# A change to a kernel

A Trainium2 kernel in raw Bass. Each change is traced through the code before it is run; then its result is given, and at the end why.

## The inputs

From the reference program:

~~~python
D_MODEL = 1024
BATCH = 1
SEQ = 256
DEPTH = 2
GRID_W = 64
N_EVEN = (DEPTH + 1) // 2
N_ODD = DEPTH // 2
D_FF = 4 * D_MODEL
NORM_EPS = 1e-6
SSD_HEAD_DIM = 64
SSD_WIDTH = D_MODEL
SSD_HEADS = SSD_WIDTH // SSD_HEAD_DIM
SSD_GROUPS = 2
SSD_STATE = 128
SSD_CONV = 5
SSD_CHUNK = 128
SSD_CONV_CH = SSD_WIDTH + 2 * SSD_GROUPS * SSD_STATE
NA_HEAD_DIM = 64
NA_WIDTH = D_MODEL
NA_HEADS = NA_WIDTH // NA_HEAD_DIM
NA_KH_MAX = 8
NA_KW = 16
AB_IN = SSD_WIDTH + SSD_CONV_CH + 2 * SSD_HEADS + 3 * NA_WIDTH
AB_MIX = SSD_WIDTH + NA_WIDTH
ML_HEADS = 8
ML_DV = 2 * D_MODEL // ML_HEADS
ML_DK = ML_DV // 2
ML_CHUNK = 128
ML_WIDTH = ML_HEADS * ML_DV
ML_QK = ML_HEADS * ML_DK
ML_IN = 2 * ML_QK + 2 * ML_WIDTH + 4 * ML_HEADS
_first_inputs = first_inputs
_narrow_inputs = first_inputs
DEPTH_2 = 1
N_MEM = 256
BRANCH_W = D_MODEL // 2
N_BRANCH = 3
MIX_W = N_BRANCH * BRANCH_W
FOX_HD = 64
FOX_HEADS = BRANCH_W // FOX_HD
FOX_W = FOX_HEADS * FOX_HD
Q_BLOCK = 128
S5_W = BRANCH_W
def setup_inputs(seed=0):
    out = dict(first_inputs(seed))
    for name, value in second_inputs(seed + 1).items():
        if name != "x":
            out[name + "_2"] = value
    return out
def setup_inputs(seed=0):
    import zlib
    import numpy as np
    out = dict(_drawn_inputs(seed))
    spreads = {}
    factors = {'norm_mix_2': 5.436,
     'fox_qnorm_2': 8.0,
     'fox_knorm_2': 8.0,
     's5_a_re_2': 64.0,
     's5_a_im_2': 49.024,
     's5_b_re_2': 64.0,
     's5_b_im_2': 64.0,
     's5_c_re_2': 64.0,
     's5_c_im_2': 64.0,
     's5_log_dt_2': 52.608,
     's5_b_glu_2': 64.0,
     'hg_onorm_2': 8.0,
     'norm_x_2': 8.0,
     'norm_mem_2': 8.0,
     'x_qnorm_2': 8.0,
     'x_knorm_2': 8.0,
     'norm_ffn_2': 16.251}
    for name, (base, spread) in spreads.items():
        noise = np.random.default_rng([zlib.crc32(name.encode()), seed]).standard_normal(out[name].shape)
        drawn = base * np.exp(spread * noise) if base else spread * noise
        out[name] = jnp.asarray(drawn.astype(out[name].dtype))
    for name, factor in factors.items():
        out[name] = (out[name] * factor).astype(out[name].dtype)
    return out
~~~

## The kernel

This version passes the check below. Parts that the changes do not touch are left out, as marked.

~~~python
from contextlib import ExitStack
import numpy as np
import concourse.bass as bass
from concourse import mybir
F32 = mybir.dt.float32
BF16 = mybir.dt.bfloat16
F32R = mybir.dt.float32r
I32 = mybir.dt.int32
ALU = mybir.AluOpType
ACT = mybir.ActivationFunctionType
AX = mybir.AxisListType.X
P = 128
TOK = 256
TT = TOK // P
D = 1024
KD = D // P
CK = 4
CN = 512
# ... lines 19 to 22 left out
EPS = 1e-6
# ... lines 24 to 27 left out
MH, MDK, MDV = 8, 128, 256
FOXH = 8
HGH = 4
S5T = 16
FF2T = 22
# ... lines 33 to 35 left out
def groups(kind, c0, c1):
# ... lines 37 to 56 left out
    ("glu", "s5_w_glu_2", 0, 4, groups("feat", 0, 512)),
    ("xv", "xv_2", 0, KD, groups("tok", 0, D)),
    ("fox_out", "w_branch_2", 0, 4, groups("tok", 0, D)),
    ("s5_out", "w_branch_2", 0, 4, groups("tok", 0, D)),
    ("hg_out", "w_branch_2", 0, 4, groups("tok", 0, D)),
    ("mix_out", "w_out_2", 0, KD, groups("tok", 0, D)),
    ("xq", "xq_2", 0, KD, groups("feat", 0, D)),
    ("xo", "xo_2", 0, KD, groups("tok", 0, D)),
    ("gate_up", "w_gate_up_2", 0, KD,
     [("feat", [256 * j, 256 * j + P, FF2T * P + 256 * j, FF2T * P + 256 * j + P]) for j in range(FF2T // 2)]),
    ("swi_down", "w_down_2", 0, FF2T, groups("tok", 0, D)),
# ... lines 68 to 72 left out
    at = 0
    for other, places in GUESTS.items():
        if other == name:
            return GUEST_GROUPS[at:at + len(places)]
        at += len(places)
    return []
# ... lines 79 to 85 stand in the diff
    own = [(kind, i, j, at) for i, (kind, at) in enumerate(grps) for j in range(len(chunks_of(kt)))]
    if name in ORDER:
        own = [next(e for e in own if e[1:3] == place) for place in ORDER[name]]
    after = dict(zip(GUESTS.get(name, []), guest_groups(name)))
# ... lines 90 to 101 left out
        for kind, _, j, cols in stream_of(name):
# ... lines 103 to 134 left out
def pack_masks():
# ... lines 136 to 139 left out
    up, lo = np.where(f >= p, zero, full), np.where(f <= p, zero, full)
    ident = np.where(f == p, one, np.uint16(0))
# ... lines 142 to 175 left out
    at, where = 0, {}
# ... lines 177 to 187 left out
    for j, at in enumerate((0, 64, 32, 96)):
# ... lines 189 to 202 left out
    at, where = 0, {}
# ... lines 204 to 208 left out
    def __init__(self, sem, before):
        self.sem, self.before = sem, before
    def at(self, n):
        return self.sem, self.before + n
class Steps:
    def __init__(self, eng, sem):
        self.eng, self.sem, self.n = eng, sem, 0
# ... lines 216 to 218 left out
    def wait(self):
        self.eng.wait_ge(self.sem, self.n)
class Arena:
    def __init__(self, tensor):
        self.t, self.at, self.size = tensor, 0, tensor.shape[1]
    def rest(self, n):
        self.at = n
# ... lines 226 to 239 left out
class Operand:
    def __init__(self, f, hi, lo, made=None):
        self.f, self.hi, self.lo, self.made = f, hi, lo, made
    def hi_tile(self, f, at=slice(None)):
        return self.hi[:, f, at]
    def lo_tile(self, f, at=slice(None)):
        return self.lo[:, f, at]
class Joined:
    def __init__(self, first, n, second):
        self.first, self.n, self.second = first, n, second
    def made(self, f):
        return self.first.made(f) if f < self.n else self.second.made(f - self.n)
    def hi_tile(self, f, at=slice(None)):
        return self.first.hi_tile(f, at) if f < self.n else self.second.hi_tile(f - self.n, at)
    def lo_tile(self, f, at=slice(None)):
        return self.first.lo_tile(f, at) if f < self.n else self.second.lo_tile(f - self.n, at)
def operand(k, at, tiles, hi_at):
    view = lambda t, c: t[:, c:c + tiles * TOK].rearrange("p (a b) -> p a b", b=TOK)
    return Operand(view(k.arena.t, at), view(k.arena_lo, hi_at), view(k.arena_lo, at))
class Core:
    def __init__(self, nc, ctx, params, consts, narrow_shape, where_p, where_c):
        self.nc, self.ctx = nc, ctx
        sb = lambda name, shape, dt=F32: ctx.enter_context(nc.sbuf_tensor(name, shape, dt))
        self.x = sb("x_res", [P, TT, D])
        self.par_all = sb("par", [P, params])
        self.con_all = sb("con", [P, consts])
# ... lines 266 to 270 left out
        self.h_hi = sb("h_hi", [P, KD, TOK], F32R)
# ... lines 272 to 274 left out
        at = -(-nc.sbuf_base // 32) * 32
# ... lines 276 to 283 left out
        self.hT, self.h_lo = views["hT"], views["hT_lo"]
# ... lines 285 to 297 left out
        self.ps = ctx.enter_context(nc.psum_tensor("ps", [P, 8, 512], F32))
        self.where_p, self.where_c = where_p, where_c
        self.sems, self.raised = {}, {}
        self.groups = 0
        self.chunks = 0
        self.act_groups = [0]
        self.dve_groups = [0]
        self.loaded = [self.sem(f"chunk_loaded{i}") for i in range(RING)]
        self.chunk_used = self.sem("chunk_used")
        self.act_took = self.sem("act_took_group")
        self.dve_took = self.sem("dve_took_group")
        self.stage_done = self.sem("stage_done")
        self.params_in, self.inputs_in = self.sem("params_in"), self.sem("inputs_in")
    def sem(self, name):
        return self.ctx.enter_context(self.nc.semaphore(name))
# ... lines 313 to 318 left out
    def par(self, name):
        at, n = self.where_p[name]
        return self.par_all[:, at:at + n]
    def con(self, name):
        at, n = self.where_c[name]
        return self.con_all[:, at:at + n]
class Stage:
    def __init__(self, k):
        self.k = k
    def tensor(self, pe):
        pass
    def scalar(self, act, st):
        pass
    def vector(self, dve, st):
        pass
# ... lines 334 to 338 left out
    for _ in range(3):
# ... lines 340 to 347 left out
    def scalar(self, act, st):
        act.wait_ge(self.k.params_in, 16)
        st(act.activation(self.k.cond[:, :], self.k.par("c"), ACT.Silu))
    def vector(self, dve, st):
        st(dve.memset(self.k.ones[:, :], 1.0))
class Inputs(Stage):
    def tensor(self, pe):
        pe.wait_ge(self.k.inputs_in, 64)
    def scalar(self, act, st):
        act.wait_ge(self.k.inputs_in, 64)
    def vector(self, dve, st):
        k = self.k
        dve.wait_ge(k.inputs_in, 64)
        st(dve.tensor_copy(k.sel[:, :], k.con("sel")))
class Norm(Stage):
    def __init__(self, k, src, nf, dst, scale, bias, xh, small):
        super().__init__(k)
        self.src, self.nf, self.dst, self.scale, self.bias = src, nf, dst, scale, bias
        self.xh, self.small = xh, small
# ... lines 367 to 389 left out
    def vector(self, dve, st):
# ... lines 391 to 394 left out
        for t in range(TT):
            dve.tensor_scalar(self.xh[:, t, :], self.src[:, t, :], s[:, 4 + t:5 + t], None,
                              ALU.mult).then_inc(m["xh"].sem, 1)
        self.take_out(dve, 1)
    def tensor(self, pe):
        k, m = self.k, self.m
        pe.wait_ge(*m["xh"].at(TT))
        for f in range(self.nf):
            for t in range(TT):
                at = (f % 2) * TOK + t * P
                last = pe.transpose(k.ps[:, 4 + f // 2, at:at + P], self.xh[:, t, f * P:(f + 1) * P],
                                    k.con("ident"))
            if f % 2:
                last.then_inc(m["turned"].sem, 1)
class TurnIn(Stage):
    m = {}
    def __init__(self, k, src, nf, hi, lo, scale, ready, bank=4):
        super().__init__(k)
        self.src, self.nf, self.hi, self.lo, self.scale, self.ready, self.bank = src, nf, hi, lo, scale, ready, bank
        marks = {n: k.mark(n, nf // 2) for n in ("turned_in", "turned_hi", "turned_lo")}
        self.m = {**self.m, **marks}
    def made(self, f):
        return [self.m["turned_hi"].at(f // 2 + 1), self.m["turned_lo"].at(f // 2 + 1)]
    def turn(self, pe):
        for j in range(self.nf // 2):
            for wait in self.ready(j):
                pe.wait_ge(*wait)
            for f in (2 * j, 2 * j + 1):
                for t in range(TT):
                    at = (f % 2) * TOK + t * P
                    last = pe.transpose(self.k.ps[:, self.bank + j, at:at + P], self.src[:, t, f * P:(f + 1) * P],
                                        self.k.con("ident"))
            last.then_inc(self.m["turned_in"].sem, 1)
    def take_hi(self, act):
        for j in range(self.nf // 2):
            act.wait_ge(*self.m["turned_in"].at(j + 1))
# ... lines 431 to 436 left out
            ins.then_inc(self.m["turned_hi"].sem, 1)
    def take_lo(self, dve):
        for j in range(self.nf // 2):
            dve.wait_ge(*self.m["turned_hi"].at(j + 1))
            bank = self.k.ps[:, self.bank + j, :].rearrange("p (a b) -> p a b", a=2)
            if self.scale is None:
                at = slice(2 * j, 2 * j + 2)
                ins = dve.tensor_tensor(self.lo[:, at, :], bank, self.hi[:, at, :].bitcast(F32), ALU.subtract)
            else:
                for f in (2 * j, 2 * j + 1):
                    ins = dve.scalar_tensor_tensor(self.lo[:, f, :], bank[:, f % 2, :], self.scale(f),
                                                   self.hi[:, f, :].bitcast(F32), ALU.mult, ALU.subtract)
            ins.then_inc(self.m["turned_lo"].sem, 1)
    def tensor(self, pe):
        self.turn(pe)
    def scalar(self, act, st):
# ... lines 453 to 486 stand in the diff
        super().__init__(k)
        self.name, self.lead = name, lead
        self.is_split = is_split
        self.act_after, self.dve_after = act_after, dve_after
        self.src, self.act_out, self.dve_out, self.guest = src, act_out, dve_out, guest
        _, _, _, self.kt, groups = next(p for p in PRODUCTS if p[0] == name)
        self.kinds = [kind for kind, _ in groups if not is_guest(kind)]
        self.nchunks = len(chunks_of(self.kt))
        self.first_group, self.first_own = k.groups, len(k.split_chunk)
# ... lines 496 to 498 left out
        for kind, i, j, _ in stream_of(name):
# ... lines 500 to 513 left out
        for _ in self.kinds:
# ... lines 515 to 518 left out
    def wait_source(self, pe, f):
        k = self.k
        if self.src.made:
            for wait in self.src.made(f):
# ... lines 523 to 537 left out
    def tensor(self, pe):
        k, src = self.k, self.src
# ... lines 540 to 542 left out
        for e, (c, i, j) in enumerate(self.own):
            kind, g, s, bank = self.kinds[i], self.first_group + i, self.first_own + e, self.pair(i)
            if j == 0 and g >= 2:
                if k.act_groups[g - 1]:
                    pe.wait_ge(k.act_took, k.act_groups[g - 1])
# ... lines 548 to 613 left out
        _, i, j = self.own[e]
# ... lines 615 to 634 left out
        for n, _ in self.guests_after.get(e, []):
# ... lines 636 to 672 left out
        _, i, j = self.own[e]
# ... lines 674 to 680 left out
        bank = self.pair(i) + (self.act_out is not None)
# ... lines 682 to 699 left out
class Chain(Stage):
    def __init__(self, k, *stages):
        super().__init__(k)
        self.stages, self.name = stages, stages[0].name
    def tensor(self, pe):
        for stage in self.stages:
            yield from stage.tensor(pe)
    def scalar(self, act, st):
        for stage in self.stages:
            yield from stage.scalar(act, st)
    def vector(self, dve, st):
        for stage in self.stages:
            yield from stage.vector(dve, st)
class Woven(Stage):
    def __init__(self, k, main, *guests):
        super().__init__(k)
        self.main, self.guests = main, guests
    def run(self, main, parts):
        for q, _ in enumerate(main):
# ... lines 719 to 723 left out
    def tensor(self, pe):
        return self.run(self.main.tensor(pe), [(g.on("pe", g.stage.tensor, pe), due) for g, due in self.guests])
    def scalar(self, act, st):
        return self.run(self.main.scalar(act, st),
                        [(g.on("act", g.stage.scalar, act, st), due) for g, due in self.guests])
    def vector(self, dve, st):
        return self.run(self.main.vector(dve, st),
                        [(g.on("dve", g.stage.vector, dve, st), due) for g, due in self.guests])
    def gpsimd(self, pool, st):
        self.main.gpsimd(pool, st)
        for g, _ in self.guests:
            g.stage.gpsimd(pool, st)
class Progress:
    def __init__(self, steps):
        self.steps, self.n = steps, 0
# ... lines 739 to 743 left out
def paced(parts, to_the_end=False):
# ... lines 745 to 754 left out
    def __init__(self, stage):
        self.stage, self.parts = stage, {}
# ... lines 757 to 761 left out
    def __init__(self, k, parts):
        super().__init__(k)
        self.parts = parts
    def tensor(self, pe):
        k = self.k
        for bank, rows, c in self.parts:
# ... lines 768 to 771 left out
    def __init__(self, k, y, gain, junk, small):
        super().__init__(k)
        self.y, self.gain, self.junk, self.small = y, gain, junk, small
        self.m = {"sq": k.mark("sums_of_squares", 2), "gain": k.mark("gain_laid_out", 1)}
    def tensor(self, pe):
        for f in range(KD):
            mm = pe.matmul(self.k.ps[:, 4 + f // 4, (f % 4) * P:(f % 4 + 1) * P],
                           self.gain[:, f:f + 1].broadcast_to([P, P]), self.k.con("ident"), start=True, stop=True)
        mm.then_inc(self.m["gain"].sem, 1)
    def scalar(self, act, st):
        for t in range(TT):
            act.activation(self.junk[:, t, :], self.y[:, t, :], ACT.Square,
                           accum_out=self.small[:, t:t + 1]).then_inc(self.m["sq"].sem, 1)
# ... lines 785 to 819 left out
        layer, part, half = n // 12, n % 12 // 2, n % 2
        at = slice(4 * half, 4 * half + 4)
        dst, b = mods[layer][:, part, at], k.par(f"ada_b{layer}{part}")[:, at]
# ... lines 823 to 826 left out
        norm = k.par(f"norm{layer}{2 * (part // 3) + (part % 3 == 2)}")[:, at]
# ... lines 828 to 832 left out
        dst = u[:, 4 * i:4 * i + 2, :]
# ... lines 834 to 837 left out
        dst = u[:, 4 * i + 2:4 * i + 4, :]
# ... lines 839 to 845 left out
    def __init__(self, k, src, nf, dst, scale=None):
        super().__init__(k)
        self.src, self.nf, self.dst, self.scale = src, nf, dst, scale
        self.turned = k.mark("bank_turned", nf // 2)
# ... lines 850 to 875 left out
    def scalar(self, act, st):
        self.take_out(act, 0)
    def vector(self, dve, st):
        self.take_out(dve, 1)
class Attention(Stage):
    def __init__(self, k, heads, w, q, keys, v, out, buf, table=None, lead=None):
        super().__init__(k)
        self.heads, self.w, self.q, self.keys, self.v, self.out = heads, w, q, keys, v, out
        self.table, self.lead = table, lead
        self.pm = buf.take(2, TT, TOK)
        self.pt = buf.take(2, 2, TOK)
        self.sb = buf.take(2, TT, TOK) if table else None
        self.small = buf.take(3, TT, 16)
# ... lines 889 to 978 left out
    def __init__(self, k, xp):
        super().__init__(k)
        self.xp = xp
    def vector(self, dve, st):
        st(dve.memset(self.xp[:, :, 0:2], 0.0))
        st(dve.memset(self.xp[:, :, TOK + 2:TOK + 4], 0.0))
def in0_stage(k, xp, xc, zs, qT, kT, v, z_in, guest):
    first = k.groups
    def xbc_act(act, st, i, bank):
        at = 4 * ((i + 2) % 3)
        return act.activation(xp[:, at:at + 2, 2:2 + TOK], bank.rearrange("p (a b) -> p a b", a=2), ACT.Identity)
    def xbc_dve(dve, st, i, bank):
        at = 4 * ((i + 2) % 3)
# ... lines 992 to 1014 left out
    st(act.activation(a, a, ACT.Exp, scale=-1.0))
# ... lines 1016 to 1021 left out
        self.tmp, self.e, self.first = tmp, e, in0.first_group
# ... lines 1023 to 1029 left out
        for _ in range(6):
# ... lines 1031 to 1036 left out
        for _ in range(6):
# ... lines 1038 to 1045 left out
        for _ in range(12):
            yield
        for half in range(2):
# ... lines 1049 to 1123 left out
        for half in range(2):
# ... lines 1125 to 1172 left out
        for at in (32, 96):
# ... lines 1174 to 1216 left out
        def take(p):
            dve.wait_ge(*m["head_out"].at(2 * p + 2))
            dve.scalar_tensor_tensor(self.xc[:, p, :], self.xc[:, p, :], k.par("d_skip")[:, p:p + 1],
                                     k.ps[:, 6, 0:TOK], ALU.mult, ALU.add).then_inc(m["head_taken"].sem, 1)
# ... lines 1221 to 1232 left out
        self.first, self.guests, self.z_in = in0.first_group, k.guests, z_in
        self.xc, self.zs, self.zs_r, self.xc_r, self.rows = xc, zs, zs_r, xc_r, rows
        self.m = {n: k.mark(n, c) for n, c in (
            ("gated", 2), ("squared", 2), ("squares_summed", 1), ("squares_taken", 1), ("ssd_scaled", KD), ("ssd_hi", KD), ("ssd_lo", KD))}
    def made(self, f):
        return [self.m["ssd_hi"].at(f + 1), self.m["ssd_lo"].at(f + 1)]
# ... lines 1239 to 1294 left out
    def __init__(self, na):
        super().__init__(na.k)
        self.na = na
    def scalar(self, act, st):
        self.na.first_tables(act)
# ... lines 1300 to 1302 left out
        self.q, self.keys, self.v, self.table, self.dram = q, keys, v, table, bias
        self.sb, self.pt, self.small, self.hi, self.lo, self.ssd, self.norm = sb, pt, small, hi, lo, ssd, norm
# ... lines 1305 to 1308 left out
    def made(self, f):
        return [self.m["heads_hi"].at(f + 1), self.m["heads_lo"].at(f + 1)]
# ... lines 1311 to 1430 left out
        for _ in range(3):
# ... lines 1432 to 1458 left out
        ig, fg, ln, lf, b, a, mm = (tmp[0:64, j, :] for j in range(7))
# ... lines 1460 to 1481 left out
        for at in (0, 32):
# ... lines 1483 to 1489 left out
        self.qT, self.kT, self.v, self.o, self.sel, self.gate = qT, kT, v, o, sel, gate
        self.h, self.e, self.sc, self.small, self.junk = h, e, sc, small, junk
        self.hi, self.lo, self.first, self.guests, self.o_in = hi, lo, first, guests, o_in
# ... lines 1493 to 1500 left out
    def made(self, f):
        return [self.m["ml_hi"].at(f + 1), self.m["ml_lo"].at(f + 1)]
    def hi_tile(self, f, at=slice(None)):
        return self.hi[f // 4 % 2][:, f // 8 * 4 + f % 4, at]
    def lo_tile(self, f, at=slice(None)):
# ... lines 1506 to 1671 left out
    ar = k.arena
    ar.rest(base)
    at_q = ar.at
    qT, kT = ar.take(8, TOK), ar.take(8, TOK)
    at_o = ar.at
# ... lines 1677 to 1679 left out
    at = ar.at
# ... lines 1681 to 1688 left out
    hi = [k.arena_lo[:, at_q + n * 8 * TOK:at_q + (n + 1) * 8 * TOK].rearrange("p (f c) -> p f c", c=TOK)
          for n in range(2)]
    lo = k.arena_lo[:, at_v:at_v + TT * MH * (MDV + 2)].rearrange("p (t a c) -> p t a c", t=TT, a=MH // 2)
# ... lines 1692 to 1696 left out
        def vector(self, dve, st):
            for t in range(TT):
                st(dve.memset(v[:, t, :, MDV:MDV + 2], 1.0))
            ident = k.con("ident")
            st(dve.tensor_tensor(sel, ident[:, 0:64], ident[:, 64:P], ALU.add))
# ... lines 1702 to 1746 left out
    def __init__(self, k, y, heads, w, factor, sq, small, extra=None):
        super().__init__(k)
        self.y, self.heads, self.w, self.factor, self.extra = y, heads, w, factor, extra
        self.sq, self.small = sq, small
# ... lines 1751 to 1773 left out
    def __init__(self, k, tmp, negc):
        super().__init__(k)
        self.tmp, self.negc = tmp, negc
        self.m = {n: k.mark(n, 1) for n in ("forget_biased", "forget_log_in", "forget_summed")}
    def tensor(self, pe):
        for _ in range(3):
            yield
# ... lines 1781 to 1801 left out
    def __init__(self, k, v, bb, spread, bT, mag, turns):
        super().__init__(k)
        self.v, self.bb, self.spread, self.bT, self.mag, self.turns = v, bb, spread, bT, mag, turns
        self.m = {"phase": k.mark("s5_phase", 2), "exp": k.mark("s5_exp", 2), "sin": k.mark("s5_sin", 2),
                  "spread": k.mark("s5_spread", 4), "turned": k.mark("s5_turned", 2), "taken": k.mark("s5_taken", 2)}
# ... lines 1807 to 2213 left out
    def __init__(self, k, qk, sq, small, qkT, in2, hgrn):
        super().__init__(k)
        self.qk, self.sq, self.small, self.qkT, self.first, self.hgrn = qk, sq, small, qkT, in2, hgrn
        self.m = {n: k.mark(n, c) for n, c in (("fox_squares", TT), ("fox_rates", 1), ("fox_scaled", TT),
                                               ("fox_turned", 4), ("fox_qk", 4))}
# ... lines 2219 to 2283 left out
    def made(self, f):
        return [self.m["heads_hi"].at(f + 1), self.m["heads_lo"].at(f + 1)]
# ... lines 2286 to 2379 left out
def in2_stage(k, fqk, fv, suT, hqT, fT, hi, hg, gl):
# ... lines 2381 to 2389 left out
    def act_after(act, st, i):
        if i == 2:
            act.wait_ge(k.dve_took, k.dve_groups[first + 3])
            st(act.activation(hqT[:, 2:4, :], hqT[:, 2:4, :], ACT.Silu))
        if i == 7:
            act.wait_ge(k.dve_took, k.dve_groups[first + 8])
# ... lines 2396 to 2399 left out
class Gates(Stage):
    def __init__(self, k, gl):
        super().__init__(k)
        self.gl, self.opened = gl, k.mark("gates_opened", 3)
    def tensor(self, pe):
        for _ in range(3):
            yield
    def vector(self, dve, st):
        for _ in range(3):
            yield
    def scalar(self, act, st):
        for n in range(3):
            at = slice(n * D, (n + 1) * D)
            act.activation(self.gl[:, :, at], self.gl[:, :, at], ACT.Sigmoid).then_inc(self.opened.sem, 1)
            yield
class DveProduct(Product):
    def __init__(self, k, name, src, take, lead=()):
        super().__init__(k, name, src, None, None, lead=lead)
        self.take = take
# ... lines 2419 to 2421 left out
def add_to_x(k):
    def take(dve, st, i, banks):
        at = slice(i * CN, (i + 1) * CN)
        return dve.tensor_tensor(k.x[:, :, at], k.x[:, :, at], banks, ALU.add)
    return take
def branch(k, name, src, gl, n, gates):
    def take(dve, st, i, banks):
        dve.wait_ge(*gates.opened.at(n + 1))
        at = slice(n * D + i * CN, n * D + (i + 1) * CN)
        if n == 0:
            return dve.tensor_tensor(gl[:, :, at], gl[:, :, at], banks, ALU.mult)
        st(dve.tensor_tensor(gl[:, :, at], gl[:, :, at], banks, ALU.mult))
        st.wait()
# ... lines 2435 to 2440 stand in the diff
        self.rows, self.junk, self.small, self.mem, self.hgrn = rows, junk, small, mem, hgrn
        self.m = {n: k.mark(n, c) for n, c in (("mem_loaded", 16), ("mem_squares", 1), ("mem_scaled", TT))}
    def tensor(self, pe):
        for _ in range(3):
            yield
# ... lines 2446 to 2470 left out
class HgNorm(Stage):
    def __init__(self, k, o, gate, junk, small, hi, lo, mem_turn):
        super().__init__(k)
        self.o, self.gate, self.junk, self.small, self.hi, self.lo, self.mem_turn = o, gate, junk, small, hi, lo, mem_turn
        self.m = {n: k.mark(n, c) for n, c in (("hgn_squares", 1), ("hgn_gated", 1), ("hgn_turned", 2),
                                               ("hgn_hi", 2), ("hgn_lo", 2))}
    def made(self, f):
        return [self.m["hgn_hi"].at(f // 2 + 1), self.m["hgn_lo"].at(f // 2 + 1)]
    def tensor(self, pe):
# ... lines 2480 to 2483 left out
        pe.wait_ge(*self.mem_turn.m["turned_lo"].at(4))
        for j in range(2):
            for f in (2 * j, 2 * j + 1):
                for t in range(TT):
                    at = (f % 2) * TOK + t * P
                    last = pe.transpose(k.ps[:, 4 + j, at:at + P], self.o[:, t, f * P:(f + 1) * P], k.con("ident"))
            last.then_inc(m["hgn_turned"].sem, 1)
# ... lines 2491 to 2530 left out
    def __init__(self, k, gate, z, z_hi, z_lo, hi, lo, glu_in):
        super().__init__(k)
        self.gate, self.z, self.z_hi, self.z_lo, self.hi, self.lo, self.glu_in = gate, z, z_hi, z_lo, hi, lo, glu_in
        self.m = {n: k.mark(n, 1) for n in ("glu_whole", "glu_product", "glu_hi", "glu_lo")}
    def made(self, f):
        return [self.m["glu_hi"].at(1), self.m["glu_lo"].at(1)]
    def tensor(self, pe):
        for _ in range(4):
            yield
# ... lines 2540 to 2558 left out
class KeyNorm(Stage):
    def __init__(self, k, rows, junk, small, kT, mem_turn, hg_norm):
        super().__init__(k)
        self.rows, self.junk, self.small, self.kT, self.mem_turn, self.hg_norm = rows, junk, small, kT, mem_turn, hg_norm
        self.m = {n: k.mark(n, c) for n, c in (("key_squares", 1), ("key_scaled", 1), ("key_turned", 4), ("key_in", 4))}
    def follow(self, keys, branch):
        self.keys, self.freed = keys.first_group, branch.first_own + len(branch.own)
    def tensor(self, pe):
# ... lines 2567 to 2570 left out
        pe.wait_ge(*self.mem_turn.m["turned_lo"].at(4))
        pe.wait_ge(*self.hg_norm.m["hgn_lo"].at(2))
        for j in range(4):
            for f in (2 * j, 2 * j + 1):
                for t in range(TT):
                    at = (f % 2) * TOK + t * P
                    last = pe.transpose(k.ps[:, 4 + j, at:at + P], self.rows[:, t, f * P:(f + 1) * P], k.con("ident"))
            last.then_inc(m["key_turned"].sem, 1)
        yield
        yield
    def scalar(self, act, st):
        k, m = self.k, self.m
        act.wait_ge(k.dve_took, k.dve_groups[self.keys + 2])
        for n in range(8):
            t, h = n // 4, n % 4
            ins = act.activation(self.junk[:, n % 4, :], self.rows[:, t, h * 256:(h + 1) * 256], ACT.Square,
                                 accum_out=self.small[:, 0, n:n + 1])
# ... lines 2588 to 2596 left out
    def take(self, eng, parity):
        k, m = self.k, self.m
        eng.wait_ge(k.chunk_used, self.freed)
        for j in range(parity, 4, 2):
            eng.wait_ge(*m["key_turned"].at(j + 1))
            for f in (2 * j, 2 * j + 1):
                src, gain = k.ps[:, 4 + j, (f % 2) * TOK:(f % 2 + 1) * TOK], k.par("x_knorm")[:, f % 2:f % 2 + 1]
# ... lines 2604 to 2607 left out
            ins.then_inc(m["key_in"].sem, 1)
    def vector(self, dve, st):
# ... lines 2610 to 2612 left out
        dve.wait_ge(k.act_took, k.act_groups[self.keys + 2])
# ... lines 2614 to 2619 left out
            if n < 7:
                st(ins)
        ins.then_inc(m["key_scaled"].sem, 1)
        yield
        yield
# ... lines 2625 to 2632 stand in the diff
                                               ("probs_in", 4), ("shares_in", 4), ("probs_turned", 4), ("probs_taken", 4),
                                               ("heads_out", 4), ("heads_hi", 4), ("heads_lo", 4))}
    def follow(self, queries, values):
        self.first, self.values = queries.first_group, values.first_group
    def made(self, f):
        return [self.m["heads_hi"].at(f // 2 + 1), self.m["heads_lo"].at(f // 2 + 1)]
    def act_out(self, act, st, i, bank):
        b = bank.rearrange("p (a b) -> p a b", a=2)
        st(act.activation(self.sqT[:, 4 * i:4 * i + 2, :], b, ACT.Square))
        for f in range(2):
            ins = act.activation(self.qT[:, 4 * i + f, :], b[:, f, :], ACT.Identity,
                                 scale=self.k.par("x_qnorm")[:, f:f + 1])
# ... lines 2645 to 2647 left out
    def dve_out(self, dve, st, i, bank):
# ... lines 2649 to 2657 left out
    def tensor(self, pe):
        k, m = self.k, self.m
        def sums(g):
            pe.wait_ge(k.act_took, k.act_groups[self.first + g + 1])
            pe.wait_ge(k.dve_took, k.dve_groups[self.first + g + 1])
            if g == 0:
                pe.wait_ge(*self.key_norm.m["key_in"].at(4))
# ... lines 2665 to 2681 left out
        def turn(h):
# ... lines 2683 to 2690 left out
            last.then_inc(m["probs_turned"].sem, 1)
        def values(h):
# ... lines 2693 to 2695 left out
            else:
                pe.wait_ge(k.act_took, k.act_groups[self.values + 2])
                pe.wait_ge(k.dve_took, k.dve_groups[self.values + 2])
# ... lines 2699 to 2716 left out
    def scalar(self, act, st):
# ... lines 2718 to 2726 left out
        def taken(h):
# ... lines 2728 to 2730 left out
            act.activation(self.pt[:, h % 2, :, :], k.ps[:, 6, :].rearrange("p (s n) -> p s n", s=2),
                           ACT.Identity).then_inc(m["probs_taken"].sem, 1)
        def high(h):
            act.wait_ge(*m["heads_out"].at(h + 1))
            act.activation(self.hi[:, 2 * h:2 * h + 2, :], k.ps[:, 7, :].rearrange("p (a b) -> p a b", a=2),
                           ACT.Identity).then_inc(m["heads_hi"].sem, 1)
# ... lines 2737 to 2746 left out
            yield
    def vector(self, dve, st):
        k, m, s = self.k, self.m, self.small
        def rates(g):
# ... lines 2751 to 2757 stand in the diff
        def maxima(h):
            dve.wait_ge(*m["scores_in"].at(h + 1))
            st(dve.tensor_reduce(s[:, 3, :, h], k.ps[:, 4 + h % 2, :].rearrange("p (t n) -> p t n", t=TT), AX, ALU.max))
            st.wait()
# ... lines 2762 to 2774 left out
        def low(h):
            at = slice(2 * h, 2 * h + 2)
            dve.wait_ge(*m["heads_hi"].at(h + 1))
            dve.tensor_tensor(self.lo[:, at, :], k.ps[:, 7, :].rearrange("p (a b) -> p a b", a=2),
                              self.hi[:, at, :].bitcast(F32), ALU.subtract).then_inc(m["heads_lo"].sem, 1)
# ... lines 2780 to 2791 left out
def block2_stages(k, base, small, mem, s5):
# ... lines 2793 to 2798 left out
    at_hi = ar.at
    hi, hg = ar.take(TT, 512), ar.take(TT, 512)
    at_gl = ar.at
    gl = ar.take(TT, 3 * D)
# ... lines 2803 to 2808 left out
    xh = ar.take(TT, D)
# ... lines 2810 to 2839 left out
    stages = [
# ... lines 2841 to 2848 left out
    junk = region(k, work + 4 * TOK * 4).take(TT * HGH, P)
# ... lines 2850 to 2854 left out
    keys = Product(k, "xk", mem_src, *to_rows(xk), lead=(mem_turn,))
# ... lines 2856 to 2875 left out
    def glu_act_after(act, st, i):
        act.wait_ge(k.dve_took, k.dve_groups[glu_first + 1])
        act.activation(s5T[:, 2:4, :], s5T[:, 2:4, :], ACT.Sigmoid).then_inc(glu_in.sem, 1)
    glu = Product(k, "glu", zo, glu_act, glu_dve, glu_act_after, None)
    glu_tail = GluTail(k, s5T, z, zo.hi, zo.lo, view(at_su + 4 * TOK, True), view(at_su, True), glu_in)
    values = Product(k, "xv", mem_src, *to_rows(xv), is_split=True)
    kT = region(k, at_fqk).take(KD, TOK)
    key_norm = KeyNorm(k, xk, junk4, small[:, 48:80].rearrange("p (a b) -> p a b", a=4), kT, mem_turn, hg_norm)
    gates = Gates(k, gl)
    fox_out = branch(k, "fox_out", Operand(None, fox.hi, fox.lo, fox.made), gl, 0, gates)
# ... lines 2886 to 2929 stand in the diff
    ar = k.arena
    small, mods = ar.take(1, 96)[:, 0, :], [ar.take(6, KD) for _ in range(2)]
    base = ar.at
    stages = [Setup(k)]
# ... lines 2934 to 2942 left out
    qT, kT, v = ar.take(KD, TOK), ar.take(KD, TOK), ar.take(TT, D)
# ... lines 2944 to 2957 left out
    xh = region(k, at_c).take(TT, D)
# ... lines 2959 to 2967 left out
    y, junk = region(k, at_c).take(TT, D), region(k, at_c + TT * D).take(TT, D)
# ... lines 2969 to 2972 left out
    norm = SsdNorm(k, xc[:, 0:KD, :], zs, ring2(at_z, KD, TOK, True), ring2(at_x, KD, TOK, True), rows, in0, z_in)
# ... lines 2974 to 3005 left out
def mlp(k, layer, mod, base, small, guest):
    ar = k.arena
    ar.rest(base)
    uo = operand(k, base, 32, base + 32 * TOK)
    ar.rest(base + 2 * 32 * TOK)
    y, xh = ar.take(TT, D), ar.take(TT, D)
# ... lines 3012 to 3014 left out
def program(nc, x, stream, params, consts, narrow, mem, masks, bias, out, where_p, where_c):
    with ExitStack() as ctx:
        k = Core(nc, ctx, params.shape[1], consts.shape[1], narrow.shape, where_p, where_c)
        stages = all_stages(k, mem, bias)
        result = k.x[:, :, :]
        steps = {n: k.sem(f"{n}_steps") for n in ("act", "dve", "pool")}
        out_stored = k.sem("out_stored")
# ... lines 3022 to 3026 left out
        def _(sp):
            sp.dma_start(k.par_all[:, :], params).then_inc(k.params_in, 16)
            def load(c, slot):
                sp.dma_start(k.ring[:, slot, :, :], stream[c]).then_inc(k.loaded[slot], 16)
            for c in range(RING):
                load(c, c)
            sp.dma_start(k.x[:, :, :], x[0].rearrange("(t p) d -> p t d", p=P)).then_inc(k.inputs_in, 16)
            sp.dma_start(k.con_all[:, :], consts).then_inc(k.inputs_in, 16)
            sp.dma_start(k.narrow[:, :, :], narrow).then_inc(k.inputs_in, 16)
            sp.dma_start(k.mask_bits[:, :], masks).then_inc(k.inputs_in, 16)
# ... lines 3037 to 3045 stand in the diff
                for _ in stage.tensor(pe) or ():
                    pass
                meet(pe, n)
        @block.scalar
        def _(act):
            st = Steps(act, steps["act"])
            for n, stage in enumerate(stages):
                for _ in stage.scalar(act, st) or ():
# ... lines 3054 to 3056 left out
        def _(dve):
# ... lines 3058 to 3063 left out
        def _(pool):
# ... lines 3065 to 3083 left out
~~~

## The check

Each version is built for the chip and then run in the instruction-level simulator with its race detector on. The run must end, and the outputs must be finite and agree with the reference within bounds. A version can fail by a data race, a semaphore race, a deadlock, NaN or inf, wrong values, a read of memory that it has not written, or a refusal by the build. The simulator fills memory that was never written with NaN and refuses most reads of bytes that still belong to an earlier tile.

## Change 1, to the kernel above

~~~diff
--- before.py
+++ after.py
@@ -79,7 +79,9 @@
 ROW0 = {"s5_out": 512, "hg_out": 1024}
 def is_guest(kind):
     return isinstance(kind, tuple)
-ORDER = {"xo": [(0, 0), (1, 0), (0, 1), (1, 1)]}
+HALVES = [(0, 0), (1, 0), (0, 1), (1, 1)]
+ORDER = {"xo": HALVES, "mix_out": HALVES,
+         "gate_up": HALVES + [(g, j) for g in range(2, FF2T // 2) for j in range(2)]}
 ORDER.update({n: [(0, 0), (0, 1), (1, 0), (1, 1), (0, 2), (1, 2), (0, 3), (1, 3)] for n in ("out0", "out1")})
 def stream_of(name):
     _, _, _, kt, grps = next(p for p in PRODUCTS if p[0] == name)
@@ -453,34 +455,111 @@
         self.take_hi(act)
     def vector(self, dve, st):
         self.take_lo(dve)
-class NormIn(TurnIn):
-    def __init__(self, k, src, gain, xh, small, halves):
-        self.m = {"half_squares": k.mark("half_squares", 2), "rows_scaled": k.mark("rows_scaled", TT)}
-        super().__init__(k, xh, KD, k.h_hi, k.h_lo, lambda f: gain[:, f:f + 1],
-                         lambda j: [self.m["rows_scaled"].at(TT)])
-        self.rows, self.xh, self.small, self.halves = src, xh, small, halves
+class TurnHalves(TurnIn):
+    def __init__(self, k, src, scale, ready, freed=()):
+        super().__init__(k, src, KD, k.h_hi, k.h_lo, scale, ready)
+        self.freed = freed
+    def turn_pair(self, pe, j):
+        for wait in [*self.ready(j), *self.freed]:
+            pe.wait_ge(*wait)
+        for f in (2 * j, 2 * j + 1):
+            for t in range(TT):
+                at = (f % 2) * TOK + t * P
+                last = pe.transpose(self.k.ps[:, 4 + j, at:at + P], self.src[:, t, f * P:(f + 1) * P],
+                                    self.k.con("ident"))
+        last.then_inc(self.m["turned_in"].sem, 1)
+    def hi_pair(self, act, j):
+        act.wait_ge(*self.m["turned_in"].at(j + 1))
+        bank = self.k.ps[:, 4 + j, :].rearrange("p (a b) -> p a b", a=2)
+        if self.scale is None:
+            ins = act.activation(self.hi[:, 2 * j:2 * j + 2, :], bank, ACT.Identity)
+        else:
+            for f in (2 * j, 2 * j + 1):
+                ins = act.activation(self.hi[:, f, :], bank[:, f % 2, :], ACT.Identity, scale=self.scale(f))
+        ins.then_inc(self.m["turned_hi"].sem, 1)
+    def lo_pair(self, dve, j):
+        dve.wait_ge(*self.m["turned_hi"].at(j + 1))
+        bank = self.k.ps[:, 4 + j, :].rearrange("p (a b) -> p a b", a=2)
+        if self.scale is None:
+            at = slice(2 * j, 2 * j + 2)
+            ins = dve.tensor_tensor(self.lo[:, at, :], bank, self.hi[:, at, :].bitcast(F32), ALU.subtract)
+        else:
+            for f in (2 * j, 2 * j + 1):
+                ins = dve.scalar_tensor_tensor(self.lo[:, f, :], bank[:, f % 2, :], self.scale(f),
+                                               self.hi[:, f, :].bitcast(F32), ALU.mult, ALU.subtract)
+        ins.then_inc(self.m["turned_lo"].sem, 1)
+    def tensor(self, pe):
+        for j in range(4):
+            self.turn_pair(pe, j)
+            yield
     def scalar(self, act, st):
-        for half in range(2):
-            for wait in self.halves(half):
-                act.wait_ge(*wait)
-            at = slice(half * CN, (half + 1) * CN)
+        for j in range(4):
+            self.hi_pair(act, j)
+            yield
+    def vector(self, dve, st):
+        for j in range(4):
+            self.lo_pair(dve, j)
+            yield
+class LateNorm(TurnHalves):
+    def __init__(self, k, gain, halves, junk, small, rate_row=None):
+        self.m = {"half_squares": k.mark("half_squares", 2)}
+        if rate_row is not None:
+            self.m.update({n: k.mark(n, 1) for n in ("rate_in", "rate_laid_out", "rate_row_in")})
+        super().__init__(k, k.x, lambda f: gain[:, f:f + 1], lambda j: halves(j // 2))
+        self.halves, self.junk, self.small, self.rate_row = halves, junk, small, rate_row
+        self.mean = small[:, 4:6]
+    def squares(self, act, half):
+        at = slice(half * CN, (half + 1) * CN)
+        for wait in self.halves(half):
+            act.wait_ge(*wait)
+        for t in range(TT):
+            n = 2 * half + t
+            ins = act.activation(self.junk[:, t, at], self.k.x[:, t, at], ACT.Square, accum_out=self.small[:, n:n + 1])
+        ins.then_inc(self.m["half_squares"].sem, 1)
+    def tensor(self, pe):
+        yield from super().tensor(pe)
+        k = self.k
+        if self.rate_row is not None:
+            pe.wait_ge(*self.m["rate_in"].at(1))
+            pe.wait_ge(*self.m["turned_lo"].at(1))
             for t in range(TT):
-                n = 2 * half + t
-                ins = act.activation(self.xh[:, t, at], self.rows[:, t, at], ACT.Square,
-                                     accum_out=self.small[:, n:n + 1])
-            ins.then_inc(self.m["half_squares"].sem, 1)
-        self.take_hi(act)
+                mm = pe.matmul(k.ps[:, 4, t * P:(t + 1) * P], self.small[:, 6 + t:7 + t].broadcast_to([P, P]),
+                               k.con("ident"), start=True, stop=True)
+            mm.then_inc(self.m["rate_laid_out"].sem, 1)
+        yield
+    def scalar(self, act, st):
+        self.hi_pair(act, 0)
+        yield
+        self.hi_pair(act, 1)
+        self.squares(act, 0)
+        yield
+        self.squares(act, 1)
+        self.hi_pair(act, 2)
+        yield
+        self.hi_pair(act, 3)
+        yield
+        if self.rate_row is not None:
+            act.wait_ge(*self.m["rate_laid_out"].at(1))
+            act.activation(self.rate_row, self.k.ps[:, 4, 0:TOK], ACT.Identity).then_inc(self.m["rate_row_in"].sem, 1)
+        yield
     def vector(self, dve, st):
-        m, s = self.m, self.small
-        dve.wait_ge(*m["half_squares"].at(2))
+        s = self.small
+        for j in range(4):
+            self.lo_pair(dve, j)
+            if j < 3:
+                yield
+        dve.wait_ge(*self.m["half_squares"].at(2))
         st(dve.tensor_tensor(s[:, 4:6], s[:, 0:2], s[:, 2:4], ALU.add))
         st.wait()
         st(dve.tensor_scalar(s[:, 4:6], s[:, 4:6], 1.0 / D, EPS, ALU.mult, ALU.add))
-        rstd(dve, st, s[:, 4:6], s[:, 6:8], s[:, 8:10])
-        for t in range(TT):
-            dve.tensor_scalar(self.xh[:, t, :], self.rows[:, t, :], s[:, 6 + t:7 + t], None,
-                              ALU.mult).then_inc(m["rows_scaled"].sem, 1)
-        self.take_lo(dve)
+        if self.rate_row is not None:
+            rstd(dve, st, s[:, 4:6], s[:, 8:10], s[:, 10:12])
+            dve.tensor_copy(s[:, 6:8], s[:, 8:10]).then_inc(self.m["rate_in"].sem, 1)
+        else:
+            st.wait()
+            st(dve.tensor_scalar(s[:, 4:6], s[:, 4:6], EPS, None, ALU.mult))
+        yield
+        yield
 class Product(Stage):
     def __init__(self, k, name, src, act_out, dve_out, act_after=None, dve_after=None, is_split=False,
                  guest=None, lead=()):
@@ -2435,6 +2514,51 @@
         to = slice(i * CN, (i + 1) * CN)
         return dve.tensor_tensor(gl[:, :, to], gl[:, :, to], gl[:, :, at], ALU.add)
     return DveProduct(k, name, src, take)
+class SwiGlu(Stage):
+    def __init__(self, k, uo, side, rate_row, norm):
+        super().__init__(k)
+        self.uo, self.side, self.rate_row, self.norm = uo, side, rate_row, norm
+        self.n = FF2T // 2
+        self.m = {n: k.mark(n, self.n) for n in ("swi_silu", "swi_product", "swi_hi", "swi_lo")}
+    def made(self, f):
+        return [self.m["swi_hi"].at(f // 2 + 1), self.m["swi_lo"].at(f // 2 + 1)]
+    def take(self, dve, st, i, banks):
+        half = lambda n: banks[:, n, :].rearrange("p (a b) -> p a b", a=2)
+        row = self.rate_row.unsqueeze(1).broadcast_to([P, 2, TOK])
+        if i == 0:
+            dve.wait_ge(*self.norm.m["rate_row_in"].at(1))
+        if i >= 2:
+            dve.wait_ge(*self.m["swi_product"].at(i - 1))
+        st(dve.tensor_tensor(self.uo.f[:, 2 * i:2 * i + 2, :], half(0), row, ALU.mult))
+        return dve.tensor_tensor(self.side[:, i % 2], half(1), row, ALU.mult)
+    def tensor(self, pe):
+        for _ in range(self.n + 1):
+            yield
+    def scalar(self, act, st):
+        k, m = self.k, self.m
+        for n in range(self.n + 1):
+            if n < self.n:
+                u = self.uo.f[:, 2 * n:2 * n + 2, :]
+                act.wait_ge(k.dve_took, k.dve_groups[self.first + n + 1])
+                act.activation(u, u, ACT.Silu).then_inc(m["swi_silu"].sem, 1)
+            if n >= 1:
+                at = slice(2 * n - 2, 2 * n)
+                act.wait_ge(*m["swi_product"].at(n))
+                act.activation(self.uo.hi[:, at, :], self.uo.f[:, at, :], ACT.Identity).then_inc(m["swi_hi"].sem, 1)
+            yield
+    def vector(self, dve, st):
+        m = self.m
+        for n in range(self.n + 1):
+            if n < self.n:
+                u = self.uo.f[:, 2 * n:2 * n + 2, :]
+                dve.wait_ge(*m["swi_silu"].at(n + 1))
+                dve.tensor_tensor(u, u, self.side[:, n % 2], ALU.mult).then_inc(m["swi_product"].sem, 1)
+            if n >= 1:
+                at = slice(2 * n - 2, 2 * n)
+                dve.wait_ge(*m["swi_hi"].at(n))
+                dve.tensor_tensor(self.uo.lo[:, at, :], self.uo.f[:, at, :], self.uo.hi[:, at, :].bitcast(F32),
+                                  ALU.subtract).then_inc(m["swi_lo"].sem, 1)
+            yield
 class MemRows(Stage):
     def __init__(self, k, rows, junk, small, mem, hgrn):
         super().__init__(k)
@@ -2625,8 +2749,9 @@
         self.take(dve, 1)
         yield
 class CrossAttention(Stage):
-    def __init__(self, k, qT, sqT, kT, v, sb, pt, small, hi, lo, key_norm):
+    def __init__(self, k, qT, sqT, kT, v, sb, pt, small, hi, lo, key_norm, eps):
         super().__init__(k)
+        self.eps = eps
         self.qT, self.sqT, self.kT, self.v, self.sb, self.pt = qT, sqT, kT, v, sb, pt
         self.small, self.hi, self.lo, self.key_norm = small, hi, lo, key_norm
         self.m = {n: k.mark(n, c) for n, c in (("xa_sums", 2), ("xa_rates", 2), ("scores_in", 4), ("maxima_in", 4),
@@ -2751,7 +2876,9 @@
             at = slice(2 * g, 2 * g + 2)
             sums = k.ps[:, 6, 0:8:2].rearrange("p (t h) -> p t h", t=TT)
             dve.wait_ge(*m["xa_sums"].at(g + 1))
-            st(dve.tensor_scalar(s[:, 4, :, at], sums, 1.0 / 256, EPS, ALU.mult, ALU.add))
+            st.wait()
+            st(dve.scalar_tensor_tensor(s[:, 4, :, at], sums, 1.0 / 256,
+                                        self.eps.unsqueeze(2).broadcast_to([P, TT, 2]), ALU.mult, ALU.add))
             rstd(dve, st, s[:, 4, :, at], s[:, 1, :, at], s[:, 5, :, at])
             dve.tensor_scalar(s[:, 1, :, at], s[:, 1, :, at], 256.0 ** -0.5, None, ALU.mult) \
                .then_inc(m["xa_rates"].sem, 1)
@@ -2886,44 +3013,43 @@
     key_norm.follow(keys, fox_out)
     s5_out = branch(k, "s5_out", Operand(None, glu_tail.hi, glu_tail.lo, glu_tail.made), gl, 1, gates)
     hg_out = branch(k, "hg_out", Operand(None, hg_norm.hi, hg_norm.lo, hg_norm.made), gl, 2, gates)
-    merged = TurnIn(k, gl[:, :, 0:D], KD, k.h_hi, k.h_lo, None,
-                    lambda j: [(k.dve_took, k.dve_groups[hg_out.first_group + j // 2 + 1])] +
-                              [key_norm.m["key_in"].at(4)])
-    mix_out = DveProduct(k, "mix_out", Operand(None, k.h_hi, k.h_lo, merged.made), add_to_x(k), lead=(merged,))
+    merged = TurnHalves(k, gl[:, :, 0:D], None,
+                        lambda j: [(k.dve_took, k.dve_groups[hg_out.first_group + j // 2 + 1])],
+                        [key_norm.m["key_in"].at(4)])
+    mix_out = DveProduct(k, "mix_out", Operand(None, k.h_hi, k.h_lo, merged.made), add_to_x(k))
     halves = lambda product: lambda half: [(k.dve_took, k.dve_groups[product.first_group + half + 1])]
-    norm_x = NormIn(k, k.x, k.par("norm_x"), rows(at_gl + TT * D), small[:, 80:96], halves(mix_out))
+    norm_x = LateNorm(k, k.par("norm_x"), halves(mix_out), rows(at_gl + TT * D), small[:, 80:96])
     at_o = at_su
     wide = lambda at: k.arena_lo[:, at:at + KD * TOK].rearrange("p (a b) -> p a b", b=TOK)
     xa_buf = region(k, at_gl)
     qT, sqT, xa_sb, xa_pt = xa_buf.take(KD, TOK), xa_buf.take(KD, TOK), xa_buf.take(2, TT, TOK), xa_buf.take(2, 2, TOK)
     cross = CrossAttention(k, qT, sqT, kT, xv, xa_sb, xa_pt,
                            k.fox_small[:, 0:48].rearrange("p (a t h) -> p a t h", a=6, t=TT), wide(at_o),
-                           wide(at_o + KD * TOK), key_norm)
-    queries = Product(k, "xq", Operand(None, k.h_hi, k.h_lo, norm_x.made), cross.act_out, cross.dve_out, lead=(norm_x,))
+                           wide(at_o + KD * TOK), key_norm, norm_x.mean)
+    queries = Product(k, "xq", Operand(None, k.h_hi, k.h_lo, norm_x.made), cross.act_out, cross.dve_out)
     cross.follow(queries, values)
     xo = DveProduct(k, "xo", Operand(None, cross.hi, cross.lo, cross.made), add_to_x(k))
+    ar.rest(base)
+    uo = operand(k, base, FF2T, base + FF2T * TOK)
+    ar.rest(base + 2 * FF2T * TOK)
+    side, rate_row = ar.take(2, 2, TOK), ar.take(1, TOK)[:, 0, :]
+    norm_ffn = LateNorm(k, k.par("norm_ffn"), halves(xo), rows(at_gl), small[:, 0:16], rate_row)
+    swi = SwiGlu(k, uo, side, rate_row, norm_ffn)
+    gate_up = DveProduct(k, "gate_up", Operand(None, k.h_hi, k.h_lo, norm_ffn.made), swi.take)
+    swi.first = gate_up.first_group
+    swi_down = DveProduct(k, "swi_down", Operand(None, uo.hi, uo.lo, swi.made), add_to_x(k))
+    k.result_groups = swi_down.first_group
     stages += [
-        Woven(k, Chain(k, keys, glu, values, fox_out, s5_out, hg_out, mix_out, queries, xo),
+        Woven(k, Chain(k, keys, glu, values, fox_out, s5_out, hg_out, mix_out, queries, xo, gate_up, swi_down),
               (Threaded(hg_norm), paced([(0, 4, 2, 14)])),
               (Threaded(gates), paced([(0, 3, 14, 30)])),
               (Threaded(glu_tail), paced([(0, 4, 22, 34)])),
               (Threaded(key_norm), paced([(0, 2, 20, 28), (2, 3, 28, 32), (3, 4, 46, 50)])),
-              (Threaded(cross), paced([(0, 4, 84, 92), (4, 8, 92, 100)], True))),
-    ]
-    ar.rest(base)
-    u, xh3 = ar.take(FF2T, TOK), ar.take(TT, D)
-    at_hi = ar.at
-    swi = k.groups
-    def a_act(act, st, i, bank):
-        return act.activation(u[:, 2 * i:2 * i + 2, :], bank.rearrange("p (a b) -> p a b", a=2), ACT.Silu)
-    def b_dve(dve, st, i, bank):
-        dve.wait_ge(k.act_took, k.act_groups[swi + i + 1])
-        dst = u[:, 2 * i:2 * i + 2, :]
-        return dve.tensor_tensor(dst, dst, bank.rearrange("p (a b) -> p a b", a=2), ALU.mult)
-    norm_ffn = NormIn(k, k.x, k.par("norm_ffn"), xh3, small[:, 0:16], halves(xo))
-    stages += [
-        Product(k, "gate_up", Operand(None, k.h_hi, k.h_lo, norm_ffn.made), a_act, b_dve, lead=(norm_ffn,)),
-        DveProduct(k, "swi_down", operand(k, base, FF2T, at_hi), add_to_x(k)),
+              (Threaded(merged), paced([(0, 2, 57, 59), (2, 4, 61, 63)])),
+              (Threaded(norm_x), paced([(0, 2, 73, 75), (2, 4, 76, 78), (4, 5, 78, 80)])),
+              (Threaded(cross), paced([(0, 4, 84, 92), (4, 8, 92, 100)])),
+              (Threaded(norm_ffn), paced([(0, 2, 105, 107), (2, 4, 109, 111), (4, 5, 113, 114)])),
+              (Threaded(swi), paced([(0, 2, 119, 125), (2, 12, 125, 205)], True))),
     ]
     return stages
 def all_stages(k, mem, bias):
@@ -3037,9 +3163,13 @@
             for c in range(RING, k.chunks):
                 sp.wait_ge(*k.release[c - RING])
                 load(c, c % RING)
+            for half in range(2):
+                at = slice(half * CN, (half + 1) * CN)
+                sp.wait_ge(k.dve_took, k.dve_groups[k.result_groups + half + 1])
+                sp.dma_start(out[0].rearrange("(t p) d -> p t d", p=P)[:, :, at], result[:, :, at]) \
+                    .then_inc(out_stored, 16)
+            sp.wait_ge(out_stored, 32)
             sp.wait_ge(k.stage_done, 3 * len(stages))
-            sp.dma_start(out[0].rearrange("(t p) d -> p t d", p=P), result).then_inc(out_stored, 16)
-            sp.wait_ge(out_stored, 16)
         @block.tensor
         def _(pe):
             for n, stage in enumerate(stages):
~~~

### Trace

1. Hunks in order.
- `ORDER` gains `mix_out` and the head of `gate_up`.
- `NormIn` gives way to `TurnHalves`/`LateNorm`. These use banks 4..7, `h_hi`/`h_lo`, marks `half_squares`, `rate_in`, `rate_laid_out`, `rate_row_in`, and `small`.
- `SwiGlu` is new: `uo`, `side`, `rate_row`, four marks of 11.
- `CrossAttention` takes `eps`, and its `rates` uses a tensor epsilon.
- Stage wiring: `mix_out`, `queries`, `gate_up` lose leads, and everything joins one `Woven`.
- The output goes out as two DMAs on `out_stored`, before `stage_done`.

2. Order lists. `mix_out` has kt 8, so 2 chunks of `CK = 4`, and two groups: (0,0),(1,0),(0,1),(1,1). `gate_up` has 11 groups of 2: four entries, then g=2..10, giving 22. The stream and the steps both come from `stream_of`. Two groups are open together, in different bank pairs.

3. Does `norm_x` overwrite `h_hi` while `mix_out` still reads it? Pairs 0,1 (f 0..3) wait `halves(0)`, i.e. `dve_took` for group 0. That needs matmuls (0,1) done, and (1,0) stands before them. The Trainium skill's TensorE page says matmuls complete in program order. What remains is (1,1), which reads f 4..7. Pairs 2,3 wait for group 1. The gate is exact. For banks 4..7, group 0 needed every `turned_lo` of `merged`, so those reads are over.

4. `norm_ffn` has the same shape after `xo`. Group 0 of `xo` consumes all eight f, hence `heads_hi`/`heads_lo` 4, so banks 4..7 are released. `queries` finished with `h_hi` long before.

5. Pacing. Four slots per 4-tile chunk fits the old numbers: keys 0-16, glu 20, values 36, three branches 44, 52, 60, mix_out 76, xq 92, xo 108, gate_up 196, swi_down 244. The yield lines are left out, so this is an inference.
- `merged`: group 0 of hg_out ends at 56, pairs 0,1 fall in 57..59. Pairs 2,3 fall in 61..63, before f 4 at 68.
- `norm_x`: group 0 ends at 72, pairs in 73..75; group 1 ends at 76, pairs in 76..78, needed at 80. This is the tightest. The `paced` body is left out; proportional pacing puts the first of them at 77.
- `norm_ffn`: 105..107 after 104, 109..111 after 108, needed at 116; the rate falls at 114, before the take at 120.

6. Yields. `LateNorm.tensor` gives 4+1, `scalar` 5, `vector` 3+2. The parts ask for 5. `TurnHalves` gives 4. `SwiGlu` gives 12 on each engine, and the parts end at 12.

7. `SwiGlu` on DVE can block itself: `take(i)` waits `swi_product` at i-1, an increment from DVE's own queue. Group 0 ends at 120, group 1 at 124, group i at 116+8i. Guest step 0 falls near 122, step 1 at 125, step n at 117+8n. take(2) at 132 wants product 0 from about 122. A middle one, take(6) at 164, wants count 5, product 4 at 149. The last, take(10) at 196, wants product 8 at 181. Conversely step 10 at 197 follows take 10. `swi_down` reaches f 20 at 216, after step 11 at 205. No cycle appears.

8. `SwiGlu` data for n=0: the take writes `uo.f[0:2]` and `side[0]`, and its returned instruction raises `dve_took`. ACT waits `dve_groups[first+1]`, applies Silu, raises `swi_silu`. DVE multiplies and raises `swi_product`. At step 1 ACT writes hi and DVE writes lo after `swi_hi`. `side[i % 2]` is reused only after product i-2. In the last trip n=11 only hi/lo of pair 10 run, count 11. Each DVE take has one PSUM input and one SBUF row, which is legal.

9. Rate row. `rstd` into s[8:10], copy to s[6:8], `rate_in`. PE waits it and `turned_lo` 1, so bank 4 is read out. The matmul of the broadcast column with `ident` gives row[n] = rate of token n in every partition, matching the token columns of the feature-major result. ACT copies it out, and `take(0)` waits `rate_row_in`. All writers precede readers.

10. Arithmetic for queries. Unscaled q has mean square m, and the true one is m·r², with r² = 1/(mean+EPS). Normalising needs m + EPS/r² = m + EPS(mean+EPS). `s[:, 4:6]` becomes exactly that after the second `tensor_scalar`, with `st.wait()` between. `norm_x.mean` is small[:,84:86], outside KeyNorm's 48:80. The `[P, TT, 2]` broadcast matches (t, h), and `rates` calls `st.wait()` first. Step 5 puts it before 84.

11. Junk areas. `rows(at_gl + TT*D)` covers floats 2048..4095 of gl, which includes gl[:,1,0:D], a source of `merged`. Can `squares(0)` destroy it early? It waits for `mix_out` group 0, which needed every `merged` pair. Later `sqT` lies there. DVE waited `half_squares` 2 before its part, and ACT's own writes follow through PE, whose `turned_hi` waits come after `squares(1)` in ACT's FIFO. `norm_ffn` junk at `at_gl` covers qT, whose last reader precedes `xo` group 0.

12. Removing the stage boundary before the MLP: `uo` covers base..base+11264, `side` to 12288, `rate_row` to 12544. The first writes (rate row, then take 0) follow the `xo` group 1 take, through `half_squares` 2. So cross hi/lo, kT and xv have no reader left. Writes to x by `swi_down` follow both the squares and the transposes.

13. Does `merged` now write `h_hi` too early? Pair 0 is gated by hg_out group 0, while group 1 still reads `hg_norm.hi`. Where that buffer lies is in left-out lines. `values` is finished by then whichever way `mem_src` is placed. The printed code shows no overlap. `key_in` 4 is kept through `freed`.

14. Output. Each half waits its own group's take. `out_stored` is waited only at 32, the full total, so no partial count can satisfy it. Nothing writes x afterwards.

15. Weighing. The riskiest new access is the write of `h_hi[:, 0:4]` during `mix_out`'s last chunk. It is closed by `halves(j // 2)` together with `HALVES`. Residual doubt lies in pacing and in the hidden placement of `hg_norm.hi`; a fault would be a deadlock or a race. The forecast is a pass.

Verdict before the run: it passes the check (chance of passing: 78 in 100).

### Result

The version deadlocked.

~~~text
DeadlockException: Deadlock detected!
simulate(): machine quiescent with 7 timeline(s) still parked — deadlock:
  Core 0: DVE waits for ACT, ACT waits for DVE.
  Core 0: DVE is stuck at I-15608 (TensorTensor, kernel.py:2555): swi_silu (Sem246) is 0 and must be >= 1. ACT I-12172 (Activation, kernel.py:2543) would add 1, but ACT is stuck at it; 10 more instructions would add to it.
  Core 0: ACT is stuck at I-12172 (Activation, kernel.py:2543): dve_took_group (Sem116) is 78 and must be >= 79. DVE I-15612 (TensorTensor, kernel.py:2533) would add 1, but comes 3 instructions after I-15608, where DVE is stuck; 12 more instructions would add to it.
  Core 0: SP is stuck at I-537 (DMACopy, kernel.py:3156): chunk_used (Sem114) is 185 and must be >= 186. PE I-9250 (Matmult, kernel.py:648) would add 1, but comes 48 instructions after I-9202, where PE is stuck; 29 more instructions would add to it.
  Core 0: PL is stuck at I-15923 (UnconditionalBranch, just after kernel.py:2310): stage_done (Sem117) is 81 and must be >= 84. ACT I-12302 (Drain, just after kernel.py:770) would add 1, but comes 80 instructions after I-12172, where ACT is stuck; 2 more instructions would add to it.
  Core 0: PE is stuck at I-9202 (EventSemaphore, just before kernel.py:648): dve_took_group (Sem116) is 78 and must be >= 79. DVE I-15612 (TensorTensor, kernel.py:2533) would add 1, but comes 3 instructions after I-15608, where DVE is stuck; 12 more instructions would add to it.
~~~

## Trying a fix

DVE is stuck in `SwiGlu.vector` at I-15608, waiting for `swi_silu` 1; ACT I-12172, which would raise it, waits for `dve_took` 79. That count belongs to I-15612, the return of `take`. With the 12 later raisers it makes 13, the 11 groups of `gate_up` plus 2 of `swi_down`, so it is `take(0)`, queued three instructions behind the stuck product. PE and SP only follow.

The cause is the pacing `(0, 2, 119, 125)`: by the trace's slots, group 0 ends at 120. Step 7 guessed 122; `paced` is left out, but a step likely falls at or just after its share's start. Then `(2, 12, 125, 205)` is wrong too: step 2 near 125, `take(2)` at 132.

Step n must lie between `take(n)` and `take(n + 2)`, which waits for product n. A window of eight slots per step supplies that.

~~~diff
--- before.py
+++ after.py
@@ -3050,5 +3050,5 @@
               (Threaded(cross), paced([(0, 4, 84, 92), (4, 8, 92, 100)])),
               (Threaded(norm_ffn), paced([(0, 2, 105, 107), (2, 4, 109, 111), (4, 5, 113, 114)])),
-              (Threaded(swi), paced([(0, 2, 119, 125), (2, 12, 125, 205)], True))),
+              (Threaded(swi), paced([(0, 12, 121, 217)], True))),
     ]
     return stages
~~~

Step n now starts its share at 121+8n, against take n near 116+8n (120 for n = 0) and take n+2 near 132+8n. Even a step at the end of its share, 129+8n, falls before that. Step 11 near 209 precedes the need for f 20 at 216. The risks are the unseen `paced` rounding, tightest at step 0, and a race or wrong value that the deadlock hid in the later swi_down or output. A pass is likely. Chance of passing: 81 in 100.

The patched version passed the check.

The run confirms that the cycle is gone and that no second fault follows in the check; the patched version was not run on a chip. It cures the order and adds no wait. The last share now ends at 217, so step 11's lead on the need for f 20 at 216 rests on a placement near the start of its share. The spread of steps within a window, the early step 2 included, is a guess at the left-out `paced`, and the slot ends rest on left-out yields; no run tested the second window alone.

## Why change 1 failed

The deciding rule is that a waiting instruction blocks what follows on its queue. The Trainium skill's PSUM page calls the ScalarE and VectorE queues strict FIFO, so a chip would hang too.

Before the change no such loop could form. ACT applied Silu in `a_act`, straight from the product's bank, and needed no DVE take for it. `b_dve` then waited for `act_took` and multiplied within its own take. The dependence ran from PE to ACT to DVE in one direction. `SwiGlu` sends it from DVE to ACT and back to DVE, so the place of each guest step on the DVE queue became a matter of correctness.

The trace in hindsight. Step 7 went wrong: "Guest step 0 falls near 122, step 1 at 125, step n at 117+8n". It took steps to fall at the end of their share of the window, without testing the other placement, and so its close, "No cycle appears", was false. The window's first number, 119, lies below the 120 that the same step gives for the end of group 0. By the same slot count, the new windows of `merged`, `norm_x` and `norm_ffn` that wait for a take open at or just past it: 57 after 56, 61 after 60, 73 after 72, 76 at 76, 105 after 104, 109 after 108.

Placed from the start, steps 0 and 1 would fall at 119 and 122, and step 2 at 125 against take 2 at 132. The trace tested DVE's wait for `swi_product` in `take`. The converse, that guest step n must follow take n on the same queue, it stated only for step 10, with the same offset. The patched version opens its window at 121, so that step n follows take n under either placement.

Step 5 left the `swi` steps untested against their takes and placed the first `norm_x` pair of its second window at 77, an end placement again. Step 15 did name pacing as residual doubt, with deadlock as a result.

To carry over. When guest steps are woven into a main stream on an in-order queue, and a guest waits through another engine for a main take on its own queue, check that every guest step is issued after the main take that feeds it and before any main take on that queue that waits for it. Test both start and end placement where the pacing rule is unseen.
